# A change to a kernel

A Trainium2 kernel in raw Bass. Each change is traced through the code before it is run; then its result is given, and at the end why.

## The inputs

From the reference program:

~~~python
D_MODEL = 1024
BATCH = 1
SEQ = 256
DEPTH = 4
N_MIXERS = 3
EPS = 1e-6
D_FF = -(-8 * D_MODEL // (3 * 256)) * 256
FOURIER_GROUP = 128
N_FOURIER_GROUPS = D_MODEL // FOURIER_GROUP
S5_GROUP = 16
S5_GROUPS = D_MODEL // S5_GROUP
S5_STATE = 64
S5_DT_MIN = 1e-3
S5_DT_MAX = 1e-1
HEAD_DIM = 64
HEADS_PER_GROUP = D_MODEL // HEAD_DIM
DILATED_GROUPS = ((128, 1), (512, 4), (2048, 16))
N_ATTN_GROUPS = len(DILATED_GROUPS)
N_ATTN_HEADS = N_ATTN_GROUPS * HEADS_PER_GROUP
QKV_WIDTH = N_ATTN_GROUPS * 3 * HEADS_PER_GROUP * HEAD_DIM
ATTN_OUT = HEADS_PER_GROUP * HEAD_DIM
NUM_BUCKETS = 32
MAX_DISTANCE = 1024
N_LAYERS_A = (DEPTH + 2) // 3
N_LAYERS_B = (DEPTH + 1) // 3
N_LAYERS_C = DEPTH // 3
DEPTH_2 = 2
SSD_HEADS = 16
SSD_HEAD_DIM = 64
D_SSD = SSD_HEADS * SSD_HEAD_DIM
SSD_GROUPS = 2
SSD_STATE = 128
SSD_CONV = 4
SSD_CHUNK = 256
CONV_DIM = D_SSD + 2 * SSD_GROUPS * SSD_STATE
ATT_HEADS = 8
ATT_HEAD_DIM = 128
D_ATT = ATT_HEADS * ATT_HEAD_DIM
IDX_HEADS = 8
def setup_inputs(seed=0):
    out = dict(first_inputs(seed))
    for name, value in second_inputs(seed + 1).items():
        if name != "x":
            out[name + "_2"] = value
    return out
def setup_inputs(seed=0):
    import zlib
    import numpy as np
    out = dict(_drawn_inputs(seed))
    spreads = {}
    factors = {'s5_lambda_re': 34.821,
     'attn_q_gain': 4.033,
     'attn_k_gain': 4.183,
     'norm_ffn1_2': 5.644,
     'norm_mix_2': 2.824,
     'conv_b_2': 11.276,
     'ssd_norm_2': 19.682,
     'norm_ffn2_2': 7.997,
     'final_norm_2': 8.055,
     'd_skip_2': 8.0}
    for name, (base, spread) in spreads.items():
        noise = np.random.default_rng([zlib.crc32(name.encode()), seed]).standard_normal(out[name].shape)
        drawn = base * np.exp(spread * noise) if base else spread * noise
        out[name] = jnp.asarray(drawn.astype(out[name].dtype))
    for name, factor in factors.items():
        out[name] = (out[name] * factor).astype(out[name].dtype)
    return out
~~~

## The kernel

This version passes the check below. Parts that the changes do not touch are left out, as marked.

~~~python
import itertools
from contextlib import ExitStack
import numpy as np
import concourse.bass as bass
from concourse import mybir
from concourse.alu_op_type import AluOpType as ALU
F32 = mybir.dt.float32
F32R = mybir.dt.float32r
ACT = mybir.ActivationFunctionType
AX = mybir.AxisListType
P = 128
D = 1024
S = 256
# ... lines 14 to 28 left out
HEADS = 16
E = 64
GROUPS = ((128, 1), (512, 4), (2048, 16))
NG = len(GROUPS)
BUCKETS = 32
MAX_DISTANCE = 1024
HB = 4
SSD_H = 16
SSD_P = 64
SSD_G = 2
# ... lines 39 to 45 left out
ROPE_D = P // 4
# ... lines 47 to 95 left out
def build(nc, A, out, stop=None):
# ... lines 97 to 99 left out
    for n, (st, after) in enumerate(zip(stages, stages[1:] + [{}])):
# ... lines 101 to 103 left out
    with ExitStack() as ctx:
        def sb(name, shape, dt=F32):
            return ctx.enter_context(nc.sbuf_tensor(name, shape, dt))
        def sem(name):
            return ctx.enter_context(nc.semaphore(name))
# ... lines 109 to 116 left out
        eps = sb("eps", [P, 1])
# ... lines 118 to 126 left out
        ident = sb("ident", [P, P])
        rope = sb("rope", [P, 4, S])
        arena = sb("arena", [P, 20672])
        psum = ctx.enter_context(nc.psum_tensor("psum", [P, 8, 512], F32))
        bank = [psum[:, i, :] for i in range(8)]
# ... lines 132 to 190 left out
        e_loaded = sem("e_loaded")
        e_made = sem("e_made")
        e_stored = sem("e_stored")
        qk_sq_ready = sem("qk_sq_ready")
# ... lines 195 to 200 stand in the diff
        bias_loaded = [sem(f"bias_loaded{i}") for i in range(3)]
        sc_ready = sem("sc_ready")
        sc_biased = sem("sc_biased")
        max_ready = sem("max_ready")
# ... lines 205 to 209 left out
        pt_copied = sem("pt_copied")
        o_ready = sem("o_ready")
        o_copied = sem("o_copied")
# ... lines 213 to 283 left out
        NC = 8
# ... lines 285 to 287 left out
            def take(cls, n):
                cls.at += n
                return arena[:, cls.at - n:cls.at]
# ... lines 291 to 338 left out
        def s5_table(r, ahead, d, f):
            c0 = f * NC + d * NC // 2
            cols = slice(c0, c0 + NC // 2)
            if d == 0:
                tab = s5.pow[:, r, ahead:ahead + S5_T, cols]
            else:
                tab = s5.pow[:, r, S5_T - 1 + ahead:(ahead - 1 if ahead else None):-1, cols]
            return tab.rearrange("p k c -> p c k").unsqueeze(3).to_broadcast([P, NC // 2, S5_T, S5_P])
        def s5_over_rows(v, d, f):
            c0 = f * NC + d * NC // 2
            return v[:, c0:c0 + NC // 2, :].unsqueeze(2).to_broadcast([P, NC // 2, S5_T, S5_P])
        def s5_part(v, d):
            return v[:, d * NC // 2:(d + 1) * NC // 2, :].rearrange("p c (k m) -> p c k m", k=S5_T)
        assert all(d % 2 == 0 for _, d in GROUPS[1:]) and GROUPS[0][1] == 1
        UNITS = 2 * HB
# ... lines 354 to 361 stand in the diff
                return []
            more = PANELS - UNITS
            p = (hb + 1) * PANELS
            return list(range(p, p + more + 1)) if s == 0 else [p + more + s]
        def da_panel(p):
            hb, i = divmod(p, PANELS)
            return hb, i, hb * QK + i if i < QK else hb * NG + i - QK
        class da:
            at = 0
            @classmethod
            def take(cls, n):
                cls.at += n
                return arena[:, cls.at - n:cls.at]
# ... lines 375 to 381 stand in the diff
        da.bias = da.take(3 * NG * S).rearrange("p (b g k) -> p b g k", b=3, g=NG)
        da.pair_ones = da.take(P)
        da.gain = da.take(2 * NG)
        n_units = HEADS * 2
        da.stat = da.take(4 * n_units).rearrange("p (r u) -> p r u", r=4)
        e_at, e_w = 9 * S, 2 * S
        da.rel = arena[0:BUCKETS, e_at:e_at + NG * HEADS]
        e_at += NG * HEADS
        da.onehot = arena[0:BUCKETS, e_at:e_at + e_w]
        da.mask = arena[0:NG * HEADS, e_at + e_w:e_at + 2 * e_w]
        da.e = arena[0:NG * HEADS, e_at + 2 * e_w:e_at + 3 * e_w]
        assert e_at + 3 * e_w <= 4096
        e_dram = nc.dram_tensor("bias_by_distance", (NG * HEADS, 2 * S), F32, kind="Internal").ap()
# ... lines 395 to 398 left out
            def take(cls, n):
                cls.at += n
                assert cls.at <= arena.shape[1], cls.at
                return arena[:, cls.at - n:cls.at]
# ... lines 403 to 415 left out
        mx.col = mx.take(CONV_T * (CONV + 1) + KT + KT + 3)
        mx.convw = mx.col[:, 0:CONV_T * CONV].rearrange("p (c k) -> p c k", c=CONV_T)
# ... lines 418 to 439 left out
        mx.at = qi_at
# ... lines 441 to 444 left out
        mx.at = raw_at
        mx.yatt = mx.take(KT * S).rearrange("p (c s) -> p c s", c=KT)
        mx.pt = mx.take(2 * S).rearrange("p (b s) -> p b s", b=2)
# ... lines 448 to 454 left out
        RELUS = 8
# ... lines 456 to 472 left out
        def _(sp):
            sp.dma_start(x[:, :, :], A["x"].rearrange("(c p) t -> p c t", p=P)).then_inc(x_loaded, 16)
            sp.dma_start(gains[:, :], A["gains"]).then_inc(const_loaded, 16)
            sp.dma_start(ident[:, :], A["ident"]).then_inc(const_loaded, 16)
            sp.dma_start(s5.par, A["s5_lam"].rearrange("p (r c) -> p r c", r=3)).then_inc(const_loaded, 16)
            for n in range(SLOTS):
                sp.dma_start(raw[:, n, :], A["panels"][n]).then_inc(panel_loaded[n], 16)
# ... lines 480 to 484 left out
            def panel_rounds(first, count):
                with sp.Fori(0, count) as i:
                    for k in range(SLOTS):
                        sp.wait_ge(lo_ready, i * SLOTS + first * SLOTS + k + 1)
                        sp.dma_start(raw[:, k, :], A["panels"][bass.ds(i * SLOTS + (SLOTS + first * SLOTS + k), 1), :, :]
                                     .rearrange("o p n -> p (o n)")).then_inc(panel_loaded[k], 16)
            if any(st["kind"] == "s5" for st in stages):
# ... lines 492 to 494 left out
                for n in range(s5_n0 + 2, s5_n0 + 5):
# ... lines 496 to 502 left out
                    sp.dma_start(raw[:, n % SLOTS, :], A["panels"][n]).then_inc(panel_loaded[n % SLOTS], 16)
# ... lines 504 to 506 left out
            for n in range(SLOTS * (rounds + 1), n_panels + 1):
                sp.wait_ge(lo_ready, n - SLOTS + 1)
                sp.dma_start(raw[:, n % SLOTS, :], A["panels"][n]).then_inc(panel_loaded[n % SLOTS], 16)
# ... lines 510 to 520 left out
        def _(pool):
            pool.memset(ones[:, :], 1.0).then_inc(const_set, 1)
            pool.memset(eps[:, :], EPS).then_inc(const_set, 1)
            pool.memset(eps_head[:, :], E * EPS).then_inc(const_set, 1)
# ... lines 525 to 530 left out
            def dilated_mixer(st):
                pool.wait_ge(x_ready, st["xr"])
                pool.dma_start(da.pair_ones, A["pair_ones"]).then_inc(e_loaded, 16)
                pool.dma_start(da.gain, A["qk_gain"]).then_inc(e_loaded, 16)
                if mixes:
# ... lines 536 to 542 stand in the diff
                    pool.dma_start(da.bias[:, u % 3], src).then_inc(bias_loaded[u % 3], 16)
                if mixes:
                    rope_cosines()
            n_prep = 0
            def then(*ins):
                nonlocal n_prep
                for q in ins:
# ... lines 550 to 552 left out
            def s5_prepare():
# ... lines 554 to 575 left out
                for k in (1, 2, 4):
                    f0, f1 = (p[:, r, k].unsqueeze(1).to_broadcast([P, k, S5_G]) for r in range(2))
# ... lines 578 to 624 left out
            def mix_loads(st):
                pool.wait_ge(x_ready, st["xr"])
                i = st["i"]
                pool.dma_start(mx.col, A["mix_col"][i]).then_inc(mix_loaded, 16)
# ... lines 629 to 634 left out
            def turn_heads(st):
# ... lines 636 to 639 left out
                for r in range(KT):
# ... lines 641 to 645 left out
                    for half in range(2):
                        rows = [slice(m * ROPE_D // 2, (m + 1) * ROPE_D // 2) for m in (half, 1 - half)]
                        pool.dma_start(swap[rows[0]], part[rows[1]]).then_inc(halves_swapped, 16)
# ... lines 649 to 655 left out
            def s5_mixer(st):
# ... lines 657 to 665 left out
                for n, f in enumerate(W_POOL):
                    if n:
                        pool.wait_ge(s5_wp_ready, n)
                    for d in range(2):
# ... lines 670 to 679 left out
                        ins = pool.tensor_tensor(w_im, w_im, tmp[:, 1], ALU.subtract)
# ... lines 681 to 697 left out
        def _(a):
# ... lines 699 to 712 left out
            def norm(st):
                n = st["norm"]
                a.wait_ge(x_loaded, 16)
                if st["late"]:
# ... lines 717 to 719 left out
                    for b in range(4):
# ... lines 721 to 723 left out
                        for c in (2 * b, 2 * b + 1):
                            ins = a.activation(h_hi[:, c], x[:, c], ACT.Copy, scale=gains[:, n * KT + c:n * KT + c + 1])
# ... lines 726 to 798 left out
            def s5_mixer(st):
                def factors(f):
                    if f == 1:
                        a.wait_ge(lo_ready, st["n0"] + 2)
                    for q in range(4):
                        n = s5_use("T", f) + q
                        a.wait_ge(s5_fill, n + 1)
                        a.activation(s5.win[f % 2][:, 4 * q:4 * q + 4, :], s5_bank(n)[:, :].rearrange(
                            "p (m q) -> p m q", m=4), ACT.Copy).then_inc(s5_evac, 1)
                def lags(f):
                    n = s5_use("K", f)
                    a.wait_ge(s5_fill, n + 1)
                    a.activation(s5.kc, s5_bank(n)[:, 0:LAGS * S5_P], ACT.Copy).then_inc(s5_evac, 1)
                def toeplitz(f):
                    for q in range(2):
                        n = s5_use("C", f) + q
                        a.wait_ge(s5_fill, n + 1)
                        a.activation(s5.tc[:, :, 4 * q:4 * q + 4, :].rearrange("p g i m -> p i g m"), s5_bank(n)[:, :].rearrange(
                            "p (i g m) -> p i g m", i=4, g=KT), ACT.Copy).then_inc(s5_evac, 1)
                def inputs(f):
                    n = s5_use("I", f)
                    a.wait_ge(s5_fill, n + 1)
                    a.activation(s5.z[:, :, f * NC:(f + 1) * NC, :], s5_bank(n)[:, :].rearrange(
                        "p (r c k) -> p r c k", r=2, c=NC), ACT.Copy).then_inc(s5_evac, 1)
# ... lines 823 to 829 left out
                for b in (0, 2):
                    a.activation(s5.u[:, b].rearrange("p g f c -> p (g f c)"), bank[b][:, :], ACT.Copy).then_inc(s5_u_copied, 1)
# ... lines 832 to 838 left out
                for b in range(2):
                    a.activation(s5.zbd[:, b].rearrange("p r c n -> p (r c) n"), zeros[:, 0:2 * S5_C].bitcast(F32).unsqueeze(
                        1).to_broadcast([P, 2 * NC, 2 * S5_C]), ACT.Copy).then_inc(s5_zeroed, 1)
                for f in range(KT):
                    a.activation(h[:, f], h[:, f], ACT.Copy, scale=s5.d[:, f:f + 1]).then_inc(s5_hd_ready, 1)
# ... lines 844 to 846 left out
                for n, f in enumerate(W_ORDER):
                    if n >= 2:
                        a.wait_ge(s5_out_ready, n - 1)
                    for d in range(2):
                        for e in range(2):
# ... lines 852 to 854 left out
                            a.activation(s5.zbd[half, n % 2, :, 4 * d:4 * d + 4, at:at + S5_C - 1],
                                         z[:, :, :, 0:S5_C - 1] if d == 0 else z[:, :, :, S5_C - 2::-1],
                                         ACT.Copy).then_inc(s5_spread, 1)
                for b in range(4):
# ... lines 859 to 861 left out
                    a.activation(h_hi[:, 2 * b:2 * b + 2, :], h[:, 2 * b:2 * b + 2, :], ACT.Copy).then_inc(s5_g_hi_ready, 1)
# ... lines 863 to 870 left out
            def dilated_mixer(st):
                n0 = st["n0"]
                def evacuate(p):
                    hb, i, c = da_panel(p)
                    b = bank[p % 3]
                    a.wait_ge(panel_done, n0 + p + 1)
                    if i < QK:
                        if c >= 2:
                            a.wait_ge(qk_ss_ready, c - 1)
                        a.activation(da.sq[:, c % 2], b[:, :], ACT.Square).then_inc(qk_sq_ready, 1)
                        if hb >= 2:
                            a.wait_ge(sc_ready, UNITS * (hb - 1))
                        g, which = i // 2, i % 2
                        a.activation(da.qk[:, hb % 2, which, g], b[:, :].rearrange("p (m n) -> p m n", m=2), ACT.Copy,
                                     scale=da.gain[:, which * NG + g:which * NG + g + 1]).then_inc(qk_copied, 1)
                    else:
                        if hb >= 2:
                            a.wait_ge(o_ready, UNITS * (hb - 1))
                        a.activation(da.v[:, hb % 2, i - QK], b[:, :].rearrange("p (m n) -> p m n", m=2),
                                     ACT.Copy).then_inc(v_copied, 1)
                    if i % 2 == 0 and 2 <= i <= QK:
                        c, g = hb * QK + i - 2, i // 2 - 1
# ... lines 893 to 903 stand in the diff
                    a.activation(da.sc[:, u % 3], da.sc[:, u % 3], ACT.Exp, bias=da.stat[:, 1, u:u + 1],
                                 accum_out=da.stat[:, 2, u:u + 1]).then_inc(p_ready, 1)
                def copy_p(u):
                    a.wait_ge(pt_ready, u + 1)
                    if u >= 2:
# ... lines 909 to 918 stand in the diff
                a.wait_ge(e_loaded, 16 * 5)
                for p in range(PANELS):
                    split(n0 + p + 2)
                    evacuate(p)
                last = n_units - UNITS
                for u in range(last):
                    panels = da_panels(u)
                    if u:
                        copy_p(u - 1)
                    split(n0 + panels[0] + 2)
                    exp(u)
                    evacuate(panels[0])
# ... lines 931 to 951 stand in the diff
                for p in range(37, 40):
                    split(n0 + p + 2)
            def rope_sines():
# ... lines 955 to 960 left out
            def mixer(st):
# ... lines 962 to 968 left out
                def keep(dst, p, func=ACT.Copy):
# ... lines 970 to 974 left out
                def relus(us):
                    for u in us:
# ... lines 977 to 981 left out
                        a.activation(mx.relu[:, u % RELUS, 0:keys], bank[4 + u % 4][:, 0:keys], ACT.Relu,
                                     scale=E ** -0.5).then_inc(relu_ready, 1)
                def copy_xt(qs):
                    for q in qs:
                        a.wait_ge(xt_ready, 4 * i + q + 1)
                        a.activation(mx.xt[:, :, q * 2 * P:(q + 1) * 2 * P], bank[5 + q % 2][:, :].rearrange(
                            "p (t n) -> p t n", t=2), ACT.Copy).then_inc(xt_copied, 1)
# ... lines 989 to 993 left out
                def copy_p(u):
                    n, keys = units * i + u, (u % 2 + 1) * P
                    a.wait_ge(att_pt_ready, n + 1)
                    if u >= 2:
                        a.wait_ge(att_o_ready, n - 1)
                    a.activation(mx.pt[:, u % 2, 0:keys], bank[6][:, 0:keys], ACT.Copy).then_inc(att_pt_copied, 1)
                def copy_o(u):
                    head, qt = u // 2, u % 2
                    a.wait_ge(att_o_ready, units * i + u + 1)
                    a.activation(mx.yatt[:, head, qt * P:(qt + 1) * P], bank[7][:, u % 2 * P:(u % 2 + 1) * P],
                                 ACT.Copy).then_inc(att_o_copied, 1)
                def upper_ssd(bs):
                    for b in bs:
                        a.wait_ge(y_normed, 4 * i + b + 1)
                        a.activation(out_pair((h_hi, act_hi), False, b), mx.y[:, 2 * b:2 * b + 2, :],
                                     ACT.Copy).then_inc(y_hi_ready, 1)
                def upper_att(bs):
                    for b in bs:
                        a.wait_ge(att_o_copied, units * i + 4 * (b + 1))
                        a.activation(out_pair((h_hi, act_hi), True, b), mx.yatt[:, 2 * b:2 * b + 2, :],
                                     ACT.Copy).then_inc(att_hi_ready, 1)
# ... lines 1015 to 1021 left out
                a.activation(mx.dt[0], b[0:SSD_H, S:2 * S], ACT.Copy).then_inc(mix_copied, 1)
# ... lines 1023 to 1027 left out
                for p in range(XBC, Q):
# ... lines 1029 to 1034 left out
                    if p == XBC:
                        a.wait_ge(tok_ready, i + 1)
                        a.activation(mx.tok, bank[7][:, 0:2 * P].rearrange("p (t n) -> p t n", t=2), ACT.Copy).then_inc(tok_copied, 1)
                        a.activation(pick_head, ident[0:SSD_H, 0:SSD_H], ACT.Copy)
                        a.activation(cs_hi, mx.small[0:SSD_H, :], ACT.Copy).then_inc(cs_hi_ready, 1)
# ... lines 1040 to 1069 left out
                for p in range(Z + 3, OUT_ATT):
# ... lines 1071 to 1078 left out
                    if p == V + 1:
                        a.wait_ge(yss_ready, i + 1)
                        a.activation(mx.rms, bank[(Z + 2) % PROJ_BANKS][:, :].rearrange("p (g s) -> p g s", g=2), ACT.Sqrt,
                                     bias=eps[:, 0:1], scale=SSD_G / D).then_inc(yrms_ready, 1)
# ... lines 1083 to 1118 left out
        def _(v):
# ... lines 1120 to 1126 left out
            def late_lo(st, b):
                n = st["norm"]
                v.wait_ge(h_hi_ready, 4 * st["hs"] + b + 1)
                for c in (2 * b, 2 * b + 1):
                    ins = v.scalar_tensor_tensor(h_lo[:, c], x[:, c], gains[:, n * KT + c:n * KT + c + 1],
                                                 h_hi[:, c].bitcast(F32), ALU.mult, ALU.subtract)
                ins.then_inc(h_lo_ready, 1)
            def norm(st):
# ... lines 1135 to 1150 left out
                for b in range(5):
                    if b < 4:
                        for c in (2 * b, 2 * b + 1):
                            ins = v.scalar_tensor_tensor(h[:, c, :], x[:, c, :], gains[:, n * KT + c:n * KT + c + 1],
# ... lines 1155 to 1253 left out
            def s5_product(out_, m, k, f, ahead, sem_part, sem_done, n):
                if n:
                    v.wait_ge(sem_done, n)
                for d in range(2):
# ... lines 1258 to 1272 left out
                    ins = v.tensor_tensor(im, im, tmp[:, 1], ALU.add if k > 0 else ALU.subtract)
                    ins.then_inc(sem_part if d == 0 else sem_done, 1)
# ... lines 1275 to 1290 left out
            def s5_mixer(st):
# ... lines 1292 to 1315 left out
                for k in range(1, S5_C - 1):
# ... lines 1317 to 1322 left out
                    ins = v.tensor_tensor(z1, z1, m2, ALU.add)
                    ins.then_inc(s5_step, 1)
# ... lines 1325 to 1334 left out
                for half in range(2):
                    if half:
                        copy_y(2)
                    tiles = slice(4 * half, 4 * half + 4)
# ... lines 1339 to 1362 left out
            def dilated_mixer(st):
                n0 = st["n0"]
                def scale_due(p):
                    hb, i, _ = da_panel(p)
# ... lines 1367 to 1388 stand in the diff
                    for g, tile in enumerate(tiles):
                        cols = slice(at, at + tile.shape[1] * P)
                        at = cols.stop
                        ins = v.scalar_tensor_tensor(da.sc[:, u % 3, cols].rearrange("p (z j) -> p z j", j=P),
                                                     da_bank(u)[:, cols].rearrange("p (z j) -> p z j", j=P),
                                                     da.rq[:, hb % 2, g, m, qt, e:e + 1], tile, ALU.mult, ALU.add)
                    ins.then_inc(sc_biased, 1)
                    v.wait_ge(sc_biased, u + 1)
# ... lines 1397 to 1400 left out
                def scale_p(u):
                    v.wait_ge(p_ready, u + 1)
                    v.reciprocal(da.stat[:, 3, u:u + 1], da.stat[:, 2, u:u + 1]).then_inc(rden_ready, 1)
                    v.wait_ge(rden_ready, u + 1)
                    v.tensor_scalar(da.sc[:, u % 3], da.sc[:, u % 3], da.stat[:, 3, u:u + 1], None,
                                    ALU.mult).then_inc(p_scaled, 1)
                def lower(b):
                    v.wait_ge(o_hi_ready, b + 1)
# ... lines 1409 to 1424 stand in the diff
                split(n0 + 38)
                for u in range(last + 1, n_units + 1):
                    if u < n_units:
                        bias(u)
                    scale_p(u - 1)
                    if u - last <= BLOCKS - 1:
                        lower(u - last - 1)
                lower(BLOCKS - 1)
# ... lines 1433 to 1436 left out
            def mixer(st):
                nonlocal n_steps
                i, n0 = st["i"], st["n0"]
                def then(*ins):
                    nonlocal n_steps
                    for q in ins:
# ... lines 1443 to 1471 left out
                def add_scores(us):
                    for u in us:
# ... lines 1474 to 1477 left out
                        if hd == 0:
                            v.wait_ge(mix_step, n_steps)
                            ins = ts(sco, mx.relu[:, u % RELUS, 0:keys], mx.wi[:, qt, hd:hd + 1], None, ALU.mult)
                        else:
                            v.wait_ge(idx_added, n)
                            ins = stt(sco, mx.relu[:, u % RELUS, 0:keys], mx.wi[:, qt, hd:hd + 1], sco, ALU.mult, ALU.add)
                        ins.then_inc(idx_added, 1)
# ... lines 1485 to 1648 left out
        def _(t):
# ... lines 1650 to 1742 left out
            def s5_mixer(st):
                half = [slice(0, S5_N), slice(S5_N, P)]
                def take(n):
                    if n == 3:
                        t.wait_ge(rms_ready, st["hn"] + 1)
                    if n >= 4:
                        t.wait_ge(s5_evac, n - 3)
                    return s5_bank(n)
                def factors(f):
                    t.wait_ge(s5_v_ready, f + 1)
                    for q in range(4):
                        to = take(s5_use("T", f) + q)
# ... lines 1755 to 1758 left out
                def lags(f):
                    to = take(s5_use("K", f))
                    t.wait_ge(s5_cbd_loaded[f % 2], 16 * (f // 2 + 1))
                    for d in (1, 0):
                        at = 0 if d else (S5_T - 1) * S5_P
                        for r in range(2):
                            for pair in range(4):
                                rows = slice(pair * 2 * S5_P, (pair + 1) * 2 * S5_P)
# ... lines 1767 to 1771 left out
                def toeplitz(f):
                    t.wait_ge(s5_evac, s5_use("K", f) + 1)
                    for q in range(2):
                        to = take(s5_use("C", f) + q)
# ... lines 1776 to 1779 left out
                def inputs(f):
                    t.wait_ge(s5_evac, s5_use("T", f) + 4)
                    to = take(s5_use("I", f))
# ... lines 1783 to 1796 left out
                def rows_of_u():
                    for g in range(2):
                        for k in range(2):
                            for b in range(4):
                                rows = slice(b * 32, (b + 1) * 32)
# ... lines 1802 to 1822 left out
                def channels_of_y(v):
                    t.wait_ge(s5_y_copied, 2 * v + 2)
                    for k in range(2):
                        for g in range(2):
                            for tb in range(4):
                                rows = slice(tb * 32, (tb + 1) * 32)
                                for b in range(4):
                                    at = k * S + v * P
                                    last = t.matmul(bank[4 + tb][b * 32:(b + 1) * 32, at:at + P],
                                                    s5.pick[rows, k, (1 - g) * S5_P:(3 - g) * S5_P],
                                                    s5.y[rows, 4 * v:4 * v + 4, 2 * b + g, :],
# ... lines 1834 to 1864 left out
                    for k in range(KT):
                        last = mm3(o[:, m * COLS:(m + 1) * COLS], (h_hi[:, k, tokens[m]], h_lo[:, k, tokens[m]]),
                                   weights(n, k * COLS, COLS), k == 0, k == KT - 1)
                last.then_inc(panel_done, 1)
            def dilated_mixer(st):
                n0 = st["n0"]
                alone = n_units - UNITS
                def sums(c):
# ... lines 1873 to 1887 stand in the diff
                        _, i3, c3 = da_panel(p - 3)
                        t.wait_ge(qk_copied if i3 < QK else v_copied, c3 + 1)
                    o = bank[p % 3]
                    if i < QK:
                        project(n0 + p, 0, o=o, parts=None if p else (h_lo_ready, 4 * st["hs"]))
                    else:
# ... lines 1894 to 1912 stand in the diff
                        t.wait_ge(pt_copied, u)
                    for i in range(4):
# ... lines 1915 to 1931 stand in the diff
                    for c in tiles:
                        for m in range(2):
                            last = mm3(bank[k][:, m * S:(m + 1) * S], weights(n0 + 36 + k, c * COLS + m * P),
                                       (h_hi[:, c], h_lo[:, c]), c + m == 0, c == KT - 1)
                        if k == 3 and c in (1, 3, 5):
                            last.then_inc(h_free, 1)
                    if tiles[-1] == KT - 1:
                        last.then_inc(panel_done, 1)
                t.wait_ge(rms_ready, st["hn"] + 1)
                t.wait_ge(e_loaded, 16 * 5)
# ... lines 1942 to 1966 stand in the diff
            def mixer(st):
                i, n0 = st["i"], st["n0"]
                units = 2 * ATT_H
                def arrive(p):
                    if p >= PROJ_BANKS:
                        t.wait_ge(mix_copied, OUT_SSD * i + p - PROJ_BANKS + 1)
                    if p >= V:
                        project_tokens(n0 + p, bank[p % PROJ_BANKS], (slice(0, P), slice(P, S)))
# ... lines 1975 to 1989 left out
                def sums(j):
                    for e in range(2):
                        n = SSD_H * i + 2 * j + e
                        if j:
                            t.wait_ge(decay_arg, n - 1)
                        head = pick_head[:, 2 * j + e:2 * j + e + 1].to_broadcast([SSD_H, P])
                        t.matmul(bank[4 + e][:, 0:S], head, cs_hi, start=True, stop=False)
                        t.matmul(bank[4 + e][:, 0:S], head, cs_lo, start=False, stop=True).then_inc(cs_ready, 1)
# ... lines 1998 to 2009 left out
                def scores(u):
                    hd, qt = divmod(u, 2)
                    t.wait_ge(heads_turned, KT * i + 4 + hd // 2 + 1)
                    if u >= 2:
                        t.wait_ge(att_biased, units * i + u - 1)
                    t.matmul(bank[4 + u % 2][:, 0:(qt + 1) * P], mx.q[:, hd, qt * P:(qt + 1) * P],
                             mx.k[:, hd, 0:(qt + 1) * P], start=True, stop=True).then_inc(att_sc_ready, 1)
# ... lines 2017 to 2024 left out
                def out_(u):
                    hd, qt = divmod(u, 2)
                    t.wait_ge(mix_copied, OUT_SSD * i + V + hd // 2 + 1)
                    t.wait_ge(att_pt_copied, units * i + u + 1)
                    if u:
                        t.wait_ge(att_o_copied, units * i + u)
                    for k in range(qt + 1):
                        last = t.matmul(bank[7][:, u % 2 * P:(u % 2 + 1) * P], mx.v[:, k, hd * P:(hd + 1) * P],
                                        mx.pt[:, u % 2, k * P:(k + 1) * P], start=(k == 0), stop=(k == qt))
                    last.then_inc(att_o_ready, 1)
# ... lines 2035 to 2043 left out
                for p in range(XBC + 1, Q):
# ... lines 2045 to 2048 left out
                    for u in range(4 * (p - Q + 4), 4 * (p - Q + 5)) if p >= Q - 4 else ():
                        qt, hd = divmod(u, IDX_H)
                        rows = slice(hd % 2 * E, hd % 2 * E + E)
                        if u >= 4:
                            t.wait_ge(relu_ready, 2 * IDX_H * i + u - 3)
                        t.matmul(bank[4 + u % 4][:, 0:(qt + 1) * P], mx.qi[rows, hd // 2, qt * P:(qt + 1) * P],
                                 mx.ki[rows, 0:(qt + 1) * P], start=True, stop=True).then_inc(idx_ready, 1)
# ... lines 2056 to 2146 left out
def lay_out(inp):
    x = np.asarray(inp["x"])[0]
    a = {"x": np.ascontiguousarray(x.T)}
    panels = []
    rows = []
# ... lines 2152 to 2165 left out
    cols = []
# ... lines 2167 to 2251 left out
def kernel(**inputs):
    import concourse.bacc as bacc
    from concourse.bass_utils import run_bass_kernel_spmd
    data, panels = lay_out({name: np.asarray(value) for name, value in inputs.items()})
# ... lines 2256 to 2264 left out
~~~

## The check

Each version is built for the chip and then run in the instruction-level simulator with its race detector on. The run must end, and the outputs must be finite and agree with the reference within bounds. A version can fail by a data race, a semaphore race, a deadlock, NaN or inf, wrong values, a read of memory that it has not written, or a refusal by the build. The simulator fills memory that was never written with NaN and refuses most reads of bytes that still belong to an earlier tile.

## Change 1, to the kernel above

~~~diff
--- before.py
+++ after.py
@@ -195,6 +195,7 @@
         qk_ss_ready = sem("qk_ss_ready")
         qk_rms_ready = sem("qk_rms_ready")
         qk_rstd_ready = sem("qk_rstd_ready")
+        qk_wide_ready = sem("qk_wide_ready")
         qk_copied = sem("qk_copied")
         qk_ready = sem("qk_ready")
         v_copied = sem("v_copied")
@@ -354,8 +355,11 @@
         QK = 2 * NG
         PANELS = 3 * NG
         BLOCKS = HEADS // HB
+        def da_unit(u):
+            hb, m, qt, e = u // UNITS, u // 4 % 2, u // 2 % 2, u % 2
+            return hb, hb * HB + 2 * m + e, m, e, qt
         def da_bank(u):
-            return bank[3] if u >= (BLOCKS - 1) * UNITS and u % 2 else bank[4]
+            return bank[3 if u % 2 else 4]
         def da_panels(u):
             hb, s = divmod(u, UNITS)
             if hb + 1 == BLOCKS:
@@ -375,7 +379,8 @@
         da.qk = da.take(2 * 2 * NG * 2 * S).rearrange("p (b w g m s) -> p b w g m s", b=2, w=2, g=NG, m=2)
         da.v = da.take(2 * NG * 2 * S).rearrange("p (b g m s) -> p b g m s", b=2, g=NG, m=2)
         da.sq = da.take(2 * 2 * S).rearrange("p (b n) -> p b n", b=2)
-        da.rs = da.take(2 * 2 * S).rearrange("p (b n) -> p b n", b=2)
+        da.rk = da.take(2 * UNITS).rearrange("p (b n) -> p b n", b=2)
+        da.take(2 * 2 * S - 2 * UNITS)
         da.rq = da.take(2 * NG * UNITS).rearrange("p (b g m t e) -> p b g m t e", b=2, g=NG, m=2, t=2)
         da.sc = da.take(3 * 2 * S).rearrange("p (b n) -> p b n", b=3)
         da.pt = da.take(2 * 2 * S).rearrange("p (b n) -> p b n", b=2)
@@ -536,7 +541,7 @@
                     rope_angles()
                 pool.wait_ge(e_stored, 16)
                 for u in range(n_units):
-                    head, qt = u // 2, u % 2
+                    _, head, _, _, qt = da_unit(u)
                     if u >= 3:
                         pool.wait_ge(sc_biased, u - 2)
                     src = bass.AP(e_dram.tensor, head * 2 * S + qt, [[2, P], [HEADS * 2 * S, NG], [1, S]])
@@ -893,11 +898,11 @@
                         a.wait_ge(qk_ss_ready, c + 2)
                         if hb >= 2:
                             a.wait_ge(sc_biased, UNITS * (hb - 1))
-                        a.activation(da.rq[:, hb % 2, g].rearrange("p m t e -> p (m t e)"), bank[3][:, 0:UNITS], ACT.Sqrt,
+                        a.activation(da.rq[:, hb % 2, g].rearrange("p m t e -> p (m t e)"), bank[7][:, S:S + UNITS], ACT.Sqrt,
                                      bias=eps_head[:, 0:1]).then_inc(qk_rms_ready, 1)
                         if c >= 4:
                             a.wait_ge(qk_ready, c - 2)
-                        a.activation(da.rs[:, c // 2 % 2], bank[5][:, :], ACT.Sqrt, bias=eps[:, 0:1],
+                        a.activation(da.rk[:, c // 2 % 2], bank[7][:, S + UNITS:S + 2 * UNITS], ACT.Sqrt, bias=eps[:, 0:1],
                                      scale=1.0 / E).then_inc(qk_rms_ready, 1)
                 def exp(u):
                     a.wait_ge(neg_ready, u + 1)
@@ -909,10 +914,9 @@
                         a.wait_ge(o_ready, u - 1)
                     a.activation(da.pt[:, u % 2], bank[6][:, :], ACT.Copy).then_inc(pt_copied, 1)
                 def copy_o(u):
-                    head, qt = u // 2, u % 2
-                    rows = slice(head % 2 * E, head % 2 * E + E)
-                    a.wait_ge(o_ready, u + 1)
-                    a.activation(h[rows, head // 2, qt::2], bank[7][rows, 0:P], ACT.Copy).then_inc(o_copied, 1)
+                    _, head, _, _, qt = da_unit(u)
+                    a.wait_ge(o_ready, u + 2)
+                    a.activation(h[:, head // 2, qt::2], bank[7][:, 0:P], ACT.Copy).then_inc(o_copied, 2)
                 def upper(b):
                     a.wait_ge(o_copied, UNITS * (b + 1))
                     a.activation(h_hi[:, 2 * b:2 * b + 2, :], h[:, 2 * b:2 * b + 2, :], ACT.Copy).then_inc(o_hi_ready, 1)
@@ -931,21 +935,21 @@
                     for p in panels[1:]:
                         split(n0 + p + 2)
                         evacuate(p)
-                    if u:
-                        copy_o(u - 1)
+                    if u and u % 2 == 0:
+                        copy_o(u - 2)
                 copy_p(last - 1)
                 split(n0 + 38)
                 exp(last)
-                copy_o(last - 1)
+                copy_o(last - 2)
                 for b in range(BLOCKS - 1):
                     upper(b)
-                for u in range(last + 1, n_units + 2):
+                for u in range(last + 1, n_units + 1):
                     if u < n_units:
                         exp(u)
-                    if u - 1 < n_units:
-                        copy_p(u - 1)
-                    if u - 2 >= last:
-                        copy_o(u - 2)
+                    copy_p(u - 1)
+                    if u - 3 >= last and (u - 3) % 2 == 0:
+                        copy_o(u - 3)
+                copy_o(n_units - 2)
                 upper(BLOCKS - 1)
                 if mixes:
                     rope_sines()
@@ -1367,22 +1371,30 @@
                     if i % 2 == 0 or not 3 <= i <= QK + 1:
                         return
                     g, c = (i - 3) // 2, hb * QK + i - 3
-                    rq, rs, k = da.rq[:, hb % 2, g], da.rs[:, c // 2 % 2], da.qk[:, hb % 2, 1, g]
+                    rq, rk = da.rq[:, hb % 2, g], da.rk[:, c // 2 % 2]
                     v.wait_ge(qk_rms_ready, c + 2)
                     v.reciprocal(rq, rq).then_inc(qk_ready, 1)
-                    v.reciprocal(rs, rs).then_inc(qk_rstd_ready, 1)
-                    v.wait_ge(qk_rstd_ready, c // 2 + 1)
+                    v.reciprocal(rk, rk).then_inc(qk_rstd_ready, 1)
+                def scale_k(p):
+                    hb, i, _ = da_panel(p)
+                    if i % 2 or not 4 <= i <= QK + 2:
+                        return
+                    g, c = (i - 4) // 2, hb * QK + i - 4
+                    k = da.qk[:, hb % 2, 1, g].rearrange("p m (j z) -> p m z j", z=2)
+                    v.wait_ge(qk_wide_ready, c // 2 + 1)
                     v.wait_ge(qk_copied, c + 2)
-                    v.tensor_tensor(k, k, rs.rearrange("p (m n) -> p m n", m=2), ALU.mult).then_inc(qk_ready, 1)
+                    for m in range(2):
+                        ins = v.tensor_tensor(k[:, m], k[:, m], bank[5][:, m * S:(m + 1) * S].rearrange(
+                            "p (z j) -> p z j", z=2), ALU.mult)
+                    ins.then_inc(qk_ready, 1)
                 def bias(u):
-                    qt = u % 2
+                    hb, _, m, e, qt = da_unit(u)
                     v.wait_ge(sc_ready, u + 1)
                     v.wait_ge(bias_loaded[u % 3], 16 * (u // 3 + 1))
                     if u >= 3:
                         v.wait_ge(pt_ready, u - 2)
                     if u % UNITS == 0:
                         v.wait_ge(qk_ready, QK * (u // UNITS + 1))
-                    hb, m, e = u // UNITS, u // 4 % 2, u // 2 % 2
                     tiles = [da.bias[:, u % 3, 0, ::-1].rearrange("p (j z) -> p z j", z=2)]
                     tiles += [da.bias[:, u % 3, g:g + 1, S - 1 - qt::-2] for g in range(1, NG)]
                     at = 0
@@ -1409,16 +1421,19 @@
                     v.tensor_tensor(h_lo[:, 2 * b:2 * b + 2, :], h[:, 2 * b:2 * b + 2, :],
                                     h_hi[:, 2 * b:2 * b + 2, :].bitcast(F32), ALU.subtract).then_inc(o_lo_ready, 1)
                 for p in range(PANELS):
+                    scale_k(p)
                     split(n0 + p + 2)
                     scale_due(p)
                 last = n_units - UNITS
                 for u in range(last):
+                    panels = da_panels(u)
+                    scale_k(panels[0])
                     bias(u)
-                    panels = da_panels(u)
                     split(n0 + panels[0] + 2)
                     scale_p(u)
                     scale_due(panels[0])
                     for p in panels[1:]:
+                        scale_k(p)
                         split(n0 + p + 2)
                         scale_due(p)
                 bias(last)
@@ -1873,15 +1888,27 @@
                     t.wait_ge(qk_sq_ready, c + 1)
                     if c >= 2:
                         t.wait_ge(qk_rms_ready, c - 1)
-                    if c % 2 == 0:
-                        for m in range(2):
-                            for qt in range(2):
-                                at = (2 * m + qt) * 2
-                                last = t.matmul(bank[3][:, at:at + 2], da.sq[:, 0, m * S + qt:(m + 1) * S:2],
+                    for m in range(2):
+                        for qt in range(2):
+                            at = S + c % 2 * UNITS + (2 * m + qt) * 2
+                            for up in range(2):
+                                first = m * S + qt + up * P
+                                last = t.matmul(bank[7][up * E:(up + 1) * E, at:at + 2], da.sq[:, c % 2, first:first + P - 1:2],
                                                 da.pair_ones[:, 0:P:E], start=True, stop=True)
-                    else:
-                        last = t.matmul(bank[5][:, :], da.pair_ones, da.sq[:, 1], start=True, stop=True)
                     last.then_inc(qk_ss_ready, 1)
+                def widen(c):
+                    t.wait_ge(qk_rstd_ready, c // 2 + 1)
+                    if c >= 2:
+                        t.wait_ge(qk_ready, c)
+                    for m in range(2):
+                        for qt in range(2):
+                            at = m * S + qt * P
+                            for e in range(2):
+                                col = (2 * m + qt) * 2 + e
+                                last = t.matmul(bank[5][e * E:(e + 1) * E, at:at + P],
+                                                da.rk[:, c // 2 % 2, col:col + 1].to_broadcast([P, E]), ident[:, :],
+                                                start=True, stop=True)
+                    last.then_inc(qk_wide_ready, 1)
                 def panel(p):
                     hb, i, _ = da_panel(p)
                     if p >= 3:
@@ -1894,19 +1921,23 @@
                         project_tokens(n0 + p, o, (slice(0, S, 2), slice(1, S, 2)))
                     if 1 <= i <= QK:
                         sums(hb * QK + i - 1)
+                    if i % 2 and 3 <= i <= QK + 1:
+                        widen(hb * QK + i - 3)
                 def scores(u):
-                    hb, head, qt = u // UNITS, u // 2, u % 2
-                    m, rows = head // 2 % 2, slice(head % 2 * E, head % 2 * E + E)
+                    hb, _, m, _, qt = da_unit(u)
                     t.wait_ge(qk_ready, QK * (hb + 1))
                     if u:
-                        t.wait_ge(sc_biased, u if u <= alone + 1 else u - 1)
-                    q, k = da.qk[rows, hb % 2, 0, :, m], da.qk[rows, hb % 2, 1, :, m]
-                    t.matmul(da_bank(u)[:, 0:S].rearrange("p (z j) -> p z j", z=2), q[:, 0, qt::2],
-                             k[:, 0, :].rearrange("p (j z) -> p z j", z=2), start=True, stop=True)
-                    for g in range(1, NG):
-                        last = t.matmul(da_bank(u)[:, S + (g - 1) * P:S + g * P], q[:, g, qt::2], k[:, g, qt::2],
-                                        start=True, stop=True)
-                    last.then_inc(sc_ready, 1)
+                        t.wait_ge(sc_biased, u)
+                    for g in range(NG):
+                        for e in range(2):
+                            rows = slice(e * E, e * E + E)
+                            q, k = da.qk[rows, hb % 2, 0, g, m], da.qk[rows, hb % 2, 1, g, m]
+                            to = da_bank(u + e)[:, S + (g - 1) * P:S + g * P] if g else \
+                                da_bank(u + e)[:, 0:S].rearrange("p (z j) -> p z j", z=2)
+                            last = t.matmul(to, q[:, qt::2], k[:, qt::2] if g else k.rearrange("p (j z) -> p z j", z=2),
+                                            start=True, stop=True)
+                            if g == NG - 1:
+                                last.then_inc(sc_ready, 1)
                 def values(u):
                     t.wait_ge(p_scaled, u + 1)
                     if u:
@@ -1915,17 +1946,18 @@
                         last = t.transpose(bank[6][:, i * P:(i + 1) * P], da.sc[:, u % 3, i * P:(i + 1) * P], ident[:, :])
                     last.then_inc(pt_ready, 1)
                 def out_(u):
-                    hb, head, qt = u // UNITS, u // 2, u % 2
-                    rows = slice(head % 2 * E, head % 2 * E + E)
-                    cols = slice(head % HB * E, head % HB * E + E)
-                    t.wait_ge(pt_copied, u + 1)
+                    hb, _, m, _, qt = da_unit(u)
+                    t.wait_ge(pt_copied, u + 2)
                     t.wait_ge(v_copied, NG * (hb + 1))
                     if u:
                         t.wait_ge(o_copied, u)
                     for i, (g, parity) in enumerate(((0, 0), (0, 1), (1, qt), (2, qt))):
-                        last = t.matmul(bank[7][rows, 0:P], da.v[:, hb % 2, g, parity, cols],
-                                        da.pt[:, u % 2, i * P:(i + 1) * P], start=(i == 0), stop=(i == 3))
-                    last.then_inc(o_ready, 1)
+                        for e in range(2):
+                            rows, cols = slice(e * E, e * E + E), slice((2 * m + e) * E, (2 * m + e + 1) * E)
+                            last = t.matmul(bank[7][rows, 0:P], da.v[:, hb % 2, g, parity, cols],
+                                            da.pt[:, (u + e) % 2, i * P:(i + 1) * P], start=(i == 0), stop=(i == 3))
+                            if i == 3:
+                                last.then_inc(o_ready, 1)
                 def output(k, tiles):
                     t.wait_ge(lo_ready, n0 + 36 + k + 1)
                     t.wait_ge(o_lo_ready, (tiles[-1] + 2) // 2)
@@ -1942,25 +1974,24 @@
                 for p in range(PANELS):
                     panel(p)
                 for u in range(alone):
-                    scores(u)
+                    if u % 2 == 0:
+                        scores(u)
                     for p in da_panels(u):
                         panel(p)
-                    if u:
-                        out_(u - 1)
+                    if u and u % 2 == 0:
+                        out_(u - 2)
                     values(u)
                 scores(alone)
-                out_(alone - 1)
-                scores(alone + 1)
                 early = list(range(KT - 2))
                 for u in range(alone, n_units):
-                    if u + 2 < n_units:
-                        scores(u + 2)
+                    if u % 2 == 0:
+                        out_(u - 2)
+                        if u + 2 < n_units:
+                            scores(u + 2)
+                    elif u > alone + 1:
+                        output((u - alone) // 2 - 1, early)
                     values(u)
-                    if u > alone:
-                        out_(u - 1)
-                    if u - alone in (2, 4, 6):
-                        output((u - alone) // 2 - 1, early)
-                out_(n_units - 1)
+                out_(n_units - 2)
                 for k in range(3):
                     output(k, [KT - 2, KT - 1])
                 output(3, early + [KT - 2, KT - 1])
~~~

### Trace

1. Hunks in order.
- A semaphore `qk_wide_ready` is added.
- `da_unit` renumbers units: `e` is the lowest bit, then `qt`, then `m`. `da_bank` gives bank 4 to even units and bank 3 to odd ones.
- `da.rs` becomes `da.rk`, 2 x 8 columns, with the remainder taken as padding.
- Pool takes `head` and `qt` from `da_unit`.
- ACT reads both square sums from bank 7: columns S to S+8 into `da.rq`, S+8 to S+16 into `da.rk`.
- `copy_o` handles a pair of units and increments `o_copied` by 2. The ACT tail loop is retimed.
- DVE: `scale_due` does only reciprocals. `scale_k` multiplies `k` by bank 5.
- PE: `sums` writes bank 7, `widen` writes bank 5, and `scores` and `out_` work on pairs. The loops are retimed.

2. Arena. `rk` takes 16 and the padding 1024-16, so the total equals the old 1024 and every later offset stands.

3. Unit mapping. u=0..7 gives (m,qt,e) = 000, 001, 010, 011, 100 and so on. For u=5: m=1, qt=0, e=1, head 3. Pool loads head 3 into slot 5%3. `bias(5)` uses `da.rq[..., 1, 0, 1]`. The `sums` column is `(2*m+qt)*2+e`, which is the `(m t e)` layout. `copy_o(4)` writes `h[:, 1, 0::2]`, with rows 0-63 head 2 and rows 64-127 head 3. The mapping agrees on all engines.

4. Values of `sums` and `widen`. `first:first+P-1:2` has 64 elements, so `up` 0 and 1 cover tokens 0-63 and 64-127 of that parity. `pair_ones[:, 0:P:E]` holds columns 0 and 64, one per head. `widen` forms broadcast(rk column) transposed times `ident`, so row block `e`, column j receives rk[j]. `k` is viewed as z j, matching `m*S+qt*P+j`. The operands are 64-row outputs at partitions 0 and 64, and `scale_k` has one PSUM input, which VectorE allows. The values are right.

5. Could `rk` or bank 5 be overwritten early? DVE increments `qk_ready` in the order rq(0), k(0), rq(2), k(2). `widen(2)` waits for 2, so k(0) has read bank 5. ACT for c=4 waits `qk_ready` 2, which follows `widen(0)` through `qk_wide_ready`. After `widen`, `scale_k(p)` runs one panel later: i=4, 6, 8 against `widen` at 3, 5, 7. A block yields six increments, as `QK*(hb+1)` requires. Closed.

6. Is there a circular wait in the main loop? At u=2, PE waits `sc_biased` 2, then runs its panel, then `out_(0)` waits `pt_copied` 2. ACT starts u=2 with `copy_p(1)`, whose `pt_ready` 2 comes from `values(1)`, already issued. Copying unit 2 waits `o_ready` 1, given by `out_(0)`. `widen` in a panel waits for `scale_due` of the same panel. That DVE step needs `bias(u)` and `exp(u)`, both fed by scores issued earlier. No cycle shows.

7. Tail, last=24. ACT calls `copy_o(22)`, then at u=27, 29, 31 copies 24, 26, 28, then 30. PE at u=24 runs `out_(22)` (`pt_copied` 24, `o_copied` 22) and `scores(26)` (`sc_biased` 26, `bias(25)` on DVE). At u=26 it runs `out_(24)`, waiting `o_copied` 24. At u=27 `output(0)` waits `o_lo_ready` 3, met by `lower(2)` at DVE u=27. At u=31 it runs `output(2)`, and finally `out_(30)` with `o_copied` 30. `output(3)` reuses bank 3 after `pt_copied` 32, which implies that `bias(31)` is done. It runs to the end.

8. PE against PE. In `scores`, e=0 uses rows 0-63 into bank 4 and e=1 rows 64-127 into bank 3, so different row tiles hit different banks. In `out_`, the two open groups lie in different quadrants of bank 7. `first_mm` clears bank times quadrant, so neither clears the other. A `sums` matmul never falls inside an `out_` group, since PE is in order. Closed.

9. Bank 7 is now written by `sums` and `out_` and read by ACT for `rq`, `rk` and `copy_o`. Is every such pair ordered? Take `sums(2)` in `panel(3)`. It waits `qk_sq_ready` 3 and `qk_rms_ready` `c - 1` = 1. ACT in `evacuate(2)` issues Square(2) (the third `qk_sq_ready`), the copy, the `rq` Sqrt (`qk_rms_ready` 1), then the `rk` Sqrt (2). A count of 1 therefore proves only the `rq` read. The `rk` read of bank 7, columns S+8 to S+16, is free to run while PE writes columns S to S+8. Before the change these were banks 5 and 3. `project(n0+3)` runs in front, but its printed panel wait is `qk_copied` 1, which is older. The insides of `project` and `split` are left out; the printed `split(n0+p+2)` for panel 3 comes before `evacuate(1)`, also older. The same holds at c=4 and every even c above it.

10. The Trainium skill's PSUM page says two engines on one bank and quadrant collide even at disjoint columns, with wrong data for the reader, and asks for guarding by bank and quadrant. Here both cover all four quadrants. The bytes differ, so only the bank rule is broken.

11. `copy_o` against `sums`. At ACT u=2 the order is `exp(2)`, `evacuate(12)`, `copy_o(0)`. PE at u=3 runs `panel(13)` with i=4, hence `sums(9)`. It waits `qk_sq_ready` 10 (panel 12, before `copy_o(0)`) and `qk_rms_ready` 8. `evacuate(11)` supplies 8 at u=1, from pair c=6. `values(2)` needs only `p_scaled` 3. No wait covers `copy_o(0)`, whose `o_copied` is awaited only by the later `out_(2)`. PE writes bank 7 columns from S while ACT may read columns 0:P. Again it is the same bank, unordered.

12. Conversely, can `out_` meet a Sqrt read? At PE u=2, `panel(12)` has i=3, and `widen(6)` waits `qk_rstd_ready` 4, which follows the Sqrts of c=6. `out_(0)` follows, so that place is ordered. At u=4, `panel(14)` (i=5) widens c=8 likewise. This side is guarded on these trips.

13. Weighing. Mapping, values, counts and progress hold. What remains is bank 7 shared between PE writes and ACT reads with no semaphore path, first at `sums(2)` against the `rk` Sqrt, then `sums(9)` against `copy_o(0)`. A detector that orders by bank should report it. One that compares bytes, or only simulated overlap, may let it through, since a whole projection usually separates them. The forecast is a PSUM bank conflict as the first failure.

Verdict before the run: it fails with a data race (chance of passing: 42 in 100).

### Result

The version failed with a data race.

~~~text
PsumBankConflict: PSUM bank conflict (core 0): PE WRITE(psum) and the earlier Activation READ(psum) both use PSUM bank 7, partitions 0-31, and nothing orders them: the earlier instruction is Activation instruction #321 and engine PE is only synchronized with Activation instructions through #320.
Prior Instruction I-1139 : ACT Activation out=[dt.float32@arena_set+10240:[[20672, 128], [1, 8]]] in=[dt.float32@psum_set+3848:[[4096, 128], [1, 8]], dt.float32@eps_set:[[1, 128], [1, 1]], 0.015625, 0] func=ActivationFunctionType.Sqrt  update:S[qk_rms_ready]++1
Current Instruction I-10153 :  PE Matmult wait:S[qk_rms_ready]>=1 out=[dt.float32@psum_set+3840:[[4096, 64], [1, 2]]] in=[dt.float32@arena_set+16176:[[20672, 128], [64, 2]], dt.float32@arena_set+9216:[[20672, 128], [2, 64]]] start_tensor_calc=True stop_tensor_calc=True tile_size=(128, 64) tile_position=(0, 0) 
~~~

## Trying a fix

Step 9 found it: I-1139, the `rk` Sqrt reading `psum_set+3848`, is Activation #321, but I-10153, `sums(2)` writing bank 7, waits `qk_rms_ready` 1, which reaches only #320. Even `c` must wait for `c`. Step 11's `copy_o` needs a wait too.

~~~diff
--- before.py
+++ after.py
@@ -1888,5 +1888,5 @@
                     t.wait_ge(qk_sq_ready, c + 1)
                     if c >= 2:
-                        t.wait_ge(qk_rms_ready, c - 1)
+                        t.wait_ge(qk_rms_ready, c - c % 2)
                     for m in range(2):
                         for qt in range(2):
@@ -1977,4 +1977,6 @@
                     if u % 2 == 0:
                         scores(u)
+                    if u > 1 and u % 2:
+                        t.wait_ge(o_copied, u - 1)
                     for p in da_panels(u):
                         panel(p)
~~~

Both Sqrts of a pair now precede the next pair's `sums`. At odd `u` the last `out_` was `out_(u - 3)`, whose `copy_o` raises `o_copied` to `u - 1`; PE waits for that before its panels. ACT reaches that copy after work already fed by PE's previous trips, so no cycle appears, though a left-out `split` wait could make one. A fault hidden behind the first, in `widen` or the tail, is the larger risk. Chance of passing: 83 in 100.

The patched version passed the check.

The check passes with both waits, so the fault is cured with the merged sums and pairing kept; the patched version was not run on a chip. "Even `c` must wait for `c`" overstates: at c=6, 12 and 18 an earlier `widen` already orders it. The `copy_o` wait, not run alone, holds the whole panel rather than its `sums`, so the projection waits too although it writes another bank; the trips u=7, 15 and 23 contain no `sums` at all. The forecast's doubt over `split` concerned left-out lines.

## Why change 1 failed

The deciding rule, from the skill's PSUM page, is that two engines on one bank and quadrant need an order even at disjoint columns. Before the change the same wait sufficed: even `c` used bank 3, whose reader is the first Sqrt of a pair, and odd `c` used bank 5, whose reader is the second. The page reports an error and wrong data on overlap, so a chip run is exposed if ACT lags.

The trace in hindsight. Step 9 decided it, with the exact pair and count. One clause in it is false: "The same holds at c=4 and every even c above it". At c=6 `widen(4)` in panel 7 has already waited `qk_rstd_ready` 3, which follows the sixth `qk_rms_ready`, so `sums(6)` is ordered; the printed waits give no such order at c=4, 8 and 10. Step 13's doubt whether the detector goes by bank or by bytes is settled: it goes by bank. Step 11's pair, `copy_o(0)` against `sums(9)`, has no order in the printed waits, but it was not run in isolation and the insides of `project` and `split` are left out; the patched version orders it through `o_copied`. Step 11 omits that `values(2)` also waits `pt_copied` 2; `out_(0)` has already waited for that count, so the conclusion is unchanged. Step 9 noted that the insides of `project` and `split` are left out; the message confirms that they give no order for the pair it names.

To carry over. When a change moves outputs from two PSUM banks into one, recount each reused wait against every read or write by another engine in the same quadrants of the merged bank. A count that proved one bank's reader done may stop just short of the other's.
